# A change to a kernel

A Trainium2 kernel in Tile. Each change is traced through the code before it is run; then its result is given, and at the end why.

## The inputs

From the reference program:

~~~python
D_MODEL = 1024
BATCH = 1
SEQ = 128
DEPTH = 2
DEC_BATCH = 1
DEC_SEQ = 512
PAST_LEN = 128
GRID_W = 64
N_AB = (DEPTH + 1) // 2
N_CD = DEPTH // 2
N_MOD = 9
D_FF = 2816
NORM_EPS = 1e-6
SHORT_CONV = 3
A_HEAD = 64
A_HEADS = 8
A_WIDTH = A_HEADS * A_HEAD
A_DECAY_LORA = 64
A_ICLR_LORA = 64
A_GATE_LORA = 128
A_GN_EPS = 64e-5
A_SPLITS = (A_WIDTH, 2 * A_WIDTH, 3 * A_WIDTH, 3 * A_WIDTH + 2 * A_DECAY_LORA, 3 * A_WIDTH + 2 * A_DECAY_LORA + 2 * A_ICLR_LORA)
A_COLS = A_SPLITS[-1] + A_GATE_LORA
B_HEADS = 4
B_DK = 128
B_DV = 128
B_WIDTH = B_HEADS * B_DV
B_CHUNK = 64
B_COLS = 4 * B_WIDTH + 4 * B_HEADS
AB_COLS = A_COLS + B_COLS
C_HEADS = 8
C_Q_RANK = 384
C_KV_RANK = 256
C_NOPE = 64
C_ROPE = 32
C_V = 64
C_WIDTH = C_HEADS * C_V
C_COLS = C_Q_RANK + C_KV_RANK + C_ROPE
ROPE_BASE = 10000.0
Q_BLOCK = 128
D_WIDTH = 512
D_ORDER = 2
D_BANDS = 16
D_EMB = 1 + 2 * D_BANDS
D_FILTER_HIDDEN = 64
D_DECAY_TARGET = 1e-2
D_FAST_PCT = 0.3
D_SLOW_PCT = 1.5
~~~

The reference program's inputs, by name, type and shape:

~~~text
x_prompt: float32 [1, 128, 1024]
x_sample: float32 [1, 512, 1024]
state_rwkv: float32 [1, 1, 2, 8, 64, 64]
state_gdn: float32 [1, 1, 2, 4, 128, 128]
cache_ckv: float32 [1, 1, 128, 256]
cache_kpe: float32 [1, 1, 128, 32]
c: float32 [1, 1024]
c_ctx: float32 [1024]
w_mod: float32 [2, 1024, 9216]
b_mod: float32 [2, 9216]
norm_ffn1: float32 [2, 1024]
norm_mix: float32 [2, 1024]
norm_ffn2: float32 [2, 1024]
ffn1_w_gu: float32 [2, 1024, 5632]
ffn1_w_down: float32 [2, 2816, 1024]
ffn2_w_gu: float32 [2, 1024, 5632]
ffn2_w_down: float32 [2, 2816, 1024]
w_out: float32 [2, 1024, 1024]
ab_w_in: float32 [1, 1024, 3984]
rwkv_mu: float32 [1, 1920]
rwkv_w0: float32 [1, 2, 512]
rwkv_w_up: float32 [1, 2, 64, 512]
rwkv_a0: float32 [1, 2, 512]
rwkv_a_up: float32 [1, 2, 64, 512]
rwkv_g_up: float32 [1, 128, 512]
rwkv_k_k: float32 [1, 512]
rwkv_k_a: float32 [1, 512]
rwkv_r_k: float32 [1, 8, 64]
rwkv_ln_w: float32 [1, 512]
rwkv_ln_b: float32 [1, 512]
gdn_conv: float32 [1, 3, 1536]
gdn_a_log: float32 [1, 2, 4]
gdn_dt_bias: float32 [1, 2, 4]
gdn_norm: float32 [1, 128]
cd_w_in: float32 [1, 1024, 2208]
mla_q_norm: float32 [1, 384]
mla_w_uq: float32 [1, 384, 768]
mla_kv_norm: float32 [1, 256]
mla_w_ukv: float32 [1, 256, 1024]
hy_conv: float32 [1, 3, 1536]
hy_w1: float32 [1, 33, 64]
hy_b1: float32 [1, 64]
hy_w2: float32 [1, 64, 64]
hy_b2: float32 [1, 64]
hy_w3: float32 [1, 64, 2048]
hy_freq: float32 [1, 2, 64]
hy_bias: float32 [1, 2, 512]
final_norm: float32 [1024]
~~~

## The kernel

This version passes the check below. Parts that the changes do not touch are left out, as marked.

~~~python
import math
import numpy as np
import concourse.bass as bass
import concourse.tile as tile
from concourse import mybir
F32 = mybir.dt.float32
F32R = mybir.dt.float32r
AF = mybir.ActivationFunctionType
ALU = mybir.AluOpType
PSUM = bass.MemoryType.PSUM
DRAM = bass.MemoryType.DRAM
P = 128
# ... lines 13 to 16 left out
H = T // 2
KD = D // P
# ... lines 19 to 21 left out
NG = 5
# ... lines 23 to 26 left out
NSB = 7
# ... lines 28 to 30 left out
HID = ("hidh0", "hidl0", "hidh1", "hidl1")
# ... lines 32 to 34 left out
CH = 64
NCH = T // CH
# ... lines 37 to 41 left out
def _field(name, n, at=[0]):
# ... lines 43 to 51 left out
def _cfield(name, n, at=[0]):
# ... lines 53 to 70 left out
    two = lambda m: np.concatenate([m, m], 0).astype(f)
# ... lines 72 to 90 left out
def _hyena_consts():
# ... lines 92 to 94 left out
    for L, order in ((LP, np.arange(LP)), (LS, _evenodd())):
# ... lines 96 to 98 left out
        lin = np.append(f(1e-4) * (f(1) - step) + f(15) * step, f(15)).astype(f)
        ang = f(2.0 * math.pi / L) * t[:, None] * lin
        feats.append(np.concatenate([tn[:, None], np.cos(ang), -np.sin(ang)], 1).astype(f)[order].T)
        lo, hi = math.log(1e-2) / 1.5, math.log(1e-2) / 0.3
        step = np.arange(511, dtype=f) / f(511)
        deltas = np.abs(np.append(f(lo) * (f(1) - step) + f(hi) * step, f(hi)).astype(f))
        win.append(np.exp(-tn[:, None] * deltas).astype(f)[order])
# ... lines 106 to 127 left out
def _pack(i):
# ... lines 129 to 138 left out
        at, n = COLS[name]
        cols[:, at:at + n] = np.asarray(a).reshape(n, P).T
    def rows(name, a, where):
        at, n = COLS[name]
# ... lines 143 to 166 left out
    gate = np.full(P, -1)
    for s in range(2):
        for d in range(2):
            for hh in range(4):
                gate[64 * s + 32 * d + hh] = base + 2048 + 8 * d + 4 * s + hh
    lst = [gate]
    for hh in range(4):
# ... lines 174 to 218 left out
class K:
    def __init__(self, tc, I, O):
        self.tc, self.nc, self.I, self.O = tc, tc.nc, I, O
# ... lines 222 to 236 left out
    def t(self, pool, shape, tag, dt=F32, bufs=None):
        bufs = self.bufs.setdefault((id(pool), tag), bufs)
        kw = {} if bufs is None else {"bufs": bufs}
        return pool.tile(shape, dt, tag=tag, name=self.name(tag), **kw)
    def mm(self, out, lhsT, rhs, start=True, stop=True):
        self.nc.tensor.matmul(out=out, lhsT=lhsT, rhs=rhs, start=start, stop=stop)
    def ps(self, tag="mm"):
        return self.psum.tile([P, 512], F32, tag=tag, name=self.name("ps"), bufs=self.tags[tag])
    def col(self, name, j=0, rows=slice(None)):
        at, n = COLS[name]
        return self.cols[rows, at + j:at + j + 1]
    def con(self, name):
        at, n = CONST[name]
        return self.const[:, at:at + n]
    def mark(self, what):
        self.marks.append((self.n, what))
    def fetch(self):
        while self.bg and self.steps and len(self.fetched) < (self.mbufs + 1) // 4:
            self.steps -= 1
            key, load, use = self.bg.pop(0)
            self.fetched.append((key, load(), use))
# ... lines 258 to 265 left out
    def settle(self):
        if self.turn is not None:
# ... lines 268 to 277 left out
        nc, I = self.nc, self.I
# ... lines 279 to 304 left out
    def banks(self, **tags):
        if self.psum is not None:
# ... lines 307 to 310 left out
    def open_x(self, src):
        self.xp = self.pool(self.name("xp"), reuse_waits="tile")
        self.x = [self.t(self.xp, [P, KD, H], f"x{c}") for c in range(2)]
        if src is not None:
            self.load_x(src)
        self.np = self.pool(self.name("np"), bufs=2, reuse_waits="tile")
    def load_x(self, src, halves=(0, 1)):
        for c in halves:
# ... lines 319 to 328 left out
    def mod_items(self, l, j):
# ... lines 330 to 333 left out
        at = {}
        def load(k):
            def go():
                out = []
                for kk in (k, k + 1):
                    for c in range(0, D, 2 * W):
                        w = self.t(self.mp, [P, 2 * W], "wmod", bufs=self.mbufs)
                        nc.sync.dma_start(out=w, in_=self.I["wmod"][l, j, kk, :, c:c + 2 * W])
                        out.append(w)
# ... lines 343 to 355 left out
        def fin():
            r = self.t(self.np, [P, H], "nsq")[:, :W]
            nc.scalar.copy(out=r, in_=at["q"][:, :W])
# ... lines 359 to 373 left out
        at, n = COLS[gname]
# ... lines 375 to 379 left out
    def load_split(self, ap, k, m=P, to=None):
        nc = self.nc
        w = self.t(self.wp, [P, KD, P], "wr", bufs=NWR)[:, :k, :m]
        if to is None:
# ... lines 384 to 386 left out
        nc.scalar.copy(out=wh, in_=w)
        nc.vector.tensor_sub(out=wl, in0=w, in1=wh.bitcast(F32))
        return wh, wl
    def split(self, hi, lo, x):
        self.nc.scalar.copy(out=hi, in_=x)
        self.nc.vector.tensor_sub(out=lo, in0=x, in1=hi.bitcast(F32))
    def mm3(self, out, w, x, k, c0=0, n=H, order=None):
        last = 3 * k - 1
        i = 0
        for kk in order or range(k):
            for a, b in ((w[0], x[0]), (w[0], x[1]), (w[1], x[0])):
                self.mm(out, a[:, kk], b[:, kk, c0:c0 + n], start=i == 0, stop=i == last)
                i += 1
    def start_norm(self, l=None, j=None, gname=None, keep=False):
        if not keep:
            self.nacc, self.nr = [None, None], [None, None]
        if l is None:
# ... lines 404 to 416 left out
    def stat_end(self, c, tag="mm"):
# ... lines 418 to 421 left out
        nc.scalar.activation(out=r, in_=q[:, :H], func=AF.Sqrt, scale=1.0 / D, bias=self.eps)
        nc.vector.reciprocal(out=r, in_=r)
    def finish_norm(self, tag="mm", ks=range(KD), raw=None):
        if self.nr[1] is None:
# ... lines 426 to 428 left out
    def modulate(self, c, k, raw=None):
        nc = self.nc
        r = self.nr[c]
        if self.h is None:
            x = self.x[c]
            nc.vector.scalar_tensor_tensor(out=x[:, k], in0=x[:, k], scalar=self.col("fin", k), in1=r, op0=ALU.mult, op1=ALU.mult)
            if k % 2 == 1:
                nc.sync.dma_start(out=self.O["y"][c, :, k - 1:k + 1], in_=x[:, k - 1:k + 1])
            return
        xn = self.t(self.np, [P, H], "nx" if raw is None or k % 2 else "nsq", bufs=None if raw is not None and k % 2 == 0 else NX)
# ... lines 439 to 441 left out
        for cond, a, b in self.spans(c):
            A, B = self.nA[:, cond, k:k + 1], self.nB[:, cond, k:k + 1]
            nc.vector.scalar_tensor_tensor(out=xn[:, a:b], in0=self.x[c][:, k, a:b], scalar=A, in1=r[:, a:b], op0=ALU.mult, op1=ALU.mult)
            if raw:
                nc.scalar.activation(out=raw[k // (KD // 2)][:, k % (KD // 2), a:b], in_=xn[:, a:b], func=AF.Identity, bias=B)
                continue
            nc.scalar.activation(out=xn[:, a:b], in_=xn[:, a:b], func=AF.Identity, bias=B)
        if raw is None:
            nc.scalar.copy(out=hi, in_=xn)
            (nc.vector if c else nc.gpsimd).tensor_tensor(out=lo, in0=xn, in1=hi.bitcast(F32), op=ALU.subtract)
    def residual(self, q, c, d, gate):
        for cond, a, b in self.spans(c):
            self.nc.vector.scalar_tensor_tensor(out=self.x[c][:, d, a:b], in0=q[:, a:b], scalar=gate[:, cond, d:d + 1],
                                                in1=self.x[c][:, d, a:b], op0=ALU.mult, op1=ALU.add)
    def branch(self, weight, x, n, gate, nxt, keep, order=None):
# ... lines 457 to 462 left out
        if nk:
            room = [self.t(pool, [P, KD, H] if cols is None else cols, g, F32R) for g in tags]
            flat = [r.rearrange("p a b -> p (a b)") for r in room]
        for c in range(2):
# ... lines 467 to 469 left out
            for i, d in enumerate(ds):
# ... lines 471 to 479 left out
                self.residual(q, c, d, gate)
# ... lines 481 to 486 left out
        if self.h is None:
            self.finish_norm()
    def quarters(self, fp, room):
# ... lines 490 to 494 left out
        part = [self.t(fp, [P, K2, H], f"b{i}", F32R) for i in range(6)]
        for r, k in ((r0a, top), (r0b, bot)):
            nc.gpsimd.tensor_tensor(out=r, in0=hi0[:, k].bitcast(F32), in1=lo0[:, k].bitcast(F32), op=ALU.add)
        def split(to, r):
            hi = nc.scalar.copy(out=to[0], in_=r)
            lo = v.tensor_sub(out=to[1], in0=r, in1=to[0].bitcast(F32))
            return to, hi, lo
        B = {"11": (hi0[:, top], lo0[:, top]), "21": (hi0[:, bot], lo0[:, bot])}
        self.finish_norm(ks=range(K2), raw=(r1a, r1b))
        hi1, lo1 = self.h[1]
        after = lambda i: self.tc.issue_after(i.ins)
# ... lines 506 to 508 left out
        B["t1"], hi, lo = split(part[:2], r0a)
        with after(hi), after(lo):
# ... lines 511 to 513 left out
            B["t2"], hi, lo = split(part[2:4], r0a)
        with after(hi), after(lo):
            B["t3"], hi, lo = split(part[4:], r1a)
        with after(hi), after(lo):
            B["t4"], hi, lo = split((hi1[:, top], lo1[:, top]), r0b)
            B["22"], hi, lo = split((hi1[:, bot], lo1[:, bot]), r1b)
        return B
    def ffn(self, l, w, nxt):
# ... lines 522 to 525 left out
        gate = self.mods[l, 3 * j + 2]
# ... lines 527 to 538 left out
        def parts(*raws):
            wh, wl = (self.t(self.wp, [P, KD, P], g, F32R) for g in ("wh", "wl"))
            at = 0
            for r, eng in raws:
                n = r.shape[1]
                hi, lo = wh[:, at:at + n], wl[:, at:at + n]
                nc.scalar.copy(out=hi, in_=r)
# ... lines 546 to 553 left out
        def first(f):
# ... lines 555 to 557 left out
            nc.scalar.copy(out=p1, in_=q)
# ... lines 559 to 561 left out
        def strip(f, B, put):
            V, G = nc.vector, nc.gpsimd
            g, a11, a12 = load(f, 0)
            _, a21, a22 = load(f, 1)
            S = [self.t(fp, [P, n, P], f"S{i}") for i, n in enumerate((K2, KD, K2))]
            s1, s2, s3, s4 = S[0], S[1][:, :K2], S[1][:, K2:], S[2]
# ... lines 568 to 577 left out
            (s1, a22), (s2, s3), (s4,) = parts((s1, G), (a22, V)), parts((S[1], V)), parts((s4, G))
            u3, c = (self.t(self.np, [P, H], g, bufs=b) for g, b in (("nsq", None), ("nx", NX)))
            if f not in early:
                p1 = product(a11, B["11"])
                nc.scalar.copy(out=u, in_=p1)
                add(g0, product(a12, B["21"]), u)
            nc.scalar.activation(out=g0, in_=g0, func=AF.Silu)
            p5 = product(s1, B["t1"])
            add(u, product(s2, B["t2"]), u)
            add(u3, product(s3, B["t3"]), u)
            add(c, p5, u3)
            add(u, p5, u)
            add(u3, product(a22, B["t4"]), u3)
            V.tensor_mul(out=u3, in0=u3, in1=g0)
            put(0, u3)
            add(u, product(s4, B["22"]), u)
# ... lines 594 to 596 left out
        for gi, (fa, fb) in enumerate(FGROUPS):
            n = fb - fa
            if gi == 0:
                for f in range(NE):
                    first(f)
                    if f == 0:
                        B = self.quarters(fp, lambda: [self.t(fp, [P, NG, H], g) for g in HID])
            hid = [self.t(fp, [P, NG, H], g, F32R) for g in HID]
            hid = [hid[:2], hid[2:]]
            for f in range(fa, fb):
                strip(f, B, lambda c, s: self.split(hid[c][0][:, f - fa], hid[c][1][:, f - fa], s))
# ... lines 608 to 614 left out
            for d in range(KD):
                ww = self.load_split(wd[d, :, fa:fb], n)
                for c in range(2):
                    q = self.ps()
                    self.mm3(q[:, :H], ww, hid[c], n)
                    self.residual(q, c, d, gate)
# ... lines 621 to 625 left out
        self.branch(lambda d: wd[d, :, fa:fb], hid, n, gate, nxt, (self.hp, ("hh", "hl"), None, KD * H // (n * P)))
        self.flush()
        self.close(fp)
    def padded(self, q, pp):
        nc = self.nc
        nc.scalar.copy(out=pp[:, 1:1 + LP], in_=q[0][:, :LP])
        nc.scalar.copy(out=pp[:, 2 + LP:2 + H], in_=q[0][:, LP:H])
        nc.scalar.copy(out=pp[:, 2 + H:2 + T], in_=q[1][:, :H])
    def pads(self, pool, n):
        out = []
        for i in range(n):
# ... lines 637 to 639 left out
            out.append(pp)
# ... lines 641 to 657 left out
    def rsqrt_cols(self, pool, src, eps, tag="t", scale=1.0):
        nc = self.nc
        r = self.t(pool, [P, T], tag)
        for c in range(2):
            nc.scalar.activation(out=r[:, c * H:c * H + H], in_=src[c][:, :H], func=AF.Sqrt, scale=scale, bias=eps)
        nc.vector.reciprocal(out=r, in_=r)
        return r
    def both(self, lhsT, rhs, tag="mx"):
# ... lines 666 to 674 left out
    def spread(self, r, wide, tag):
        n = T // P
        self.nc.scalar.copy(out=wide.rearrange("p (c t) -> p c t", t=CH), in_=r.unsqueeze(2).broadcast_to([P, 2 * n, CH]))
        for a in range(0, n, 4):
# ... lines 679 to 682 left out
            yield slice(P * a, P * b), q[:, :P * (b - a)]
    def invert_blocks(self, eng, L, X, j0, tmp):
        n = 32
        np_, nj = X.shape[:2]
        for s in range(j0, n - 1):
# ... lines 688 to 690 left out
            eng.tensor_tensor(out=tm, in0=L[s // 16][:, s % 16, t].unsqueeze(1).broadcast_to([np_, a, b]),
                              in1=X[:, :a, s].unsqueeze(2).broadcast_to([np_, a, b]), op=ALU.mult)
            eng.tensor_tensor(out=X[:, :a, t], in0=X[:, :a, t], in1=tm, op=ALU.subtract)
# ... lines 694 to 699 left out
    def in_proj0(self, h, first):
        nc, I = self.nc, self.I
# ... lines 702 to 705 left out
        at, n = COLS["mu"]
# ... lines 707 to 710 left out
        def gate():
            q = self.strip(I["abg"][0], h)
            o = self.t(ip, [P, T], "o", bufs=2)
            for c in range(2):
                nc.scalar.copy(out=o[:, c * H:c * H + H], in_=q[c][:, :H])
# ... lines 716 to 730 left out
        def shift(i, mi, func=None):
            q = first[i] if i < 2 else self.strip(I["abr"][i], h)
# ... lines 733 to 737 left out
            for a, b, g in ((0, LP, 0), (LP, T, 1)):
                nc.scalar.activation(out=o[:, a:b], in_=p[:, a + 1 + g:b + 1 + g], func=AF.Copy, scale=omu[:, mi:mi + 1])
                nc.vector.scalar_tensor_tensor(out=o[:, a:b], in0=nb[:, a + g:b + g], scalar=hmu[:, mi:mi + 1],
                                               in1=o[:, a:b], op0=ALU.mult, op1=ALU.add)
            if func is not None:
# ... lines 743 to 753 left out
        gate()
# ... lines 755 to 760 left out
    def conv3(self, p, w, out):
        nc = self.nc
        for a, b, g in ((0, LP, 0), (LP, T, 1)):
            o = out[:, a:b]
            a, b = a + g, b + g
            nc.scalar.activation(out=o, in_=p[:, a + 1:b + 1], func=AF.Copy, scale=w[1])
            nc.vector.scalar_tensor_tensor(out=o, in0=p[:, a:b], scalar=w[0], in1=o, op0=ALU.mult, op1=ALU.add)
            nc.vector.scalar_tensor_tensor(out=o, in0=p[:, a + 2:b + 2], scalar=w[2], in1=o, op0=ALU.mult, op1=ALU.add)
    def mixers0(self, h):
        nc, I = self.nc, self.I
        self.banks(mm=4, ma=3, mt=1)
        self.mark("in0")
        first = self.early([I["abr"][0], I["abr"][1]], h, "mt")
# ... lines 774 to 776 left out
        rest = self.in_proj0(h, first)
# ... lines 778 to 809 left out
        self.banks(ma=2, mt=1, mj=1, mc=2, mg=2)
# ... lines 811 to 814 left out
        for i in range(NZ):
            z = self.t(self.rt, [P, 2, 2, P], f"Z{i}"), self.t(self.rt, [P, 2, P], f"B{i}")
            for a in z:
                nc.gpsimd.memset(a, 0.0)
            self.zeroed.append(z)
        self.halves, self.zi2 = [[[self.t(self.rt, [P, P], f"h{i}{j}{k}") for k in range(3)] for j in range(2)] for i in range(2)], 0
        for a in [a for i in self.halves for j in i for a in j]:
            nc.gpsimd.memset(a, 0.0)
        self.tc.swap_default_side()
        sets.append(self.pool("set2", bufs=1, reuse_waits="tile"))
        self.tc.swap_default_side()
        run = {}
        def advance(now, n):
# ... lines 828 to 831 left out
            while left:
                for i in list(left):
                    self.mark(f"C{i}")
                    r = next(run[i], False)
                    if r is not None:
                        left[i] -= 1
                        if r is False or not left[i]:
# ... lines 839 to 867 left out
        at, n = COLS["k_a"]
# ... lines 869 to 872 left out
    def rwkv_prep(self, hp, xp):
        nc, I, ra = self.nc, self.I, self.ar
# ... lines 875 to 883 left out
        nc.scalar.activation(out=sq, in_=k, func=AF.Square, scale=kc)
# ... lines 885 to 898 left out
        L = self.t(xp, [P, 2 * NCH, CH], "L")
        eG = self.t(xp, [P, 2, NCH], "eG")
        sa = []
        for d in range(2):
# ... lines 903 to 909 left out
            sa.append((sig, a))
        PQ, ks = [], []
        for d in range(2):
            pt, qt = sa[d]
            rd = (lambda x: ch(x)) if d == 0 else (lambda x: ch(x)[:, :, ::-1])
            G = self.w()
            nc.vector.tensor_tensor_scan(out=G, data0=self.reset, data1=pt, initial=0.0, op0=ALU.mult, op1=ALU.add)
            nc.gpsimd.tensor_tensor(out=pt, in0=G, in1=pt, op=ALU.subtract)
            nc.scalar.activation(out=pt, in_=pt, func=AF.Exp, scale=-KAPPA)
# ... lines 919 to 921 left out
            nc.scalar.activation(out=rt, in_=G, func=AF.Exp, scale=-KAPPA)
# ... lines 923 to 925 left out
            nc.scalar.activation(out=G, in_=G, func=AF.Exp, scale=KAPPA)
            kd = self.t(ra, [P, T], "kd", bufs=2)
            nc.scalar.activation(out=kd, in_=qt, func=AF.Identity, scale=self.col("k_a", hp), bias=self.oka[:, hp:hp + 1])
# ... lines 929 to 932 left out
            PQ.append((ch(pt), ch(qt)))
            ks.append((kd, G))
# ... lines 935 to 939 left out
        def late():
# ... lines 941 to 943 left out
            for c0 in range(0, NCH, n):
                qs = [self.ps("ma"), self.ps("ma")]
                for i in range(n):
                    for d in range(2):
                        for hh, q in enumerate(qs):
                            hr = slice(64 * hh, 64 * hh + 64)
                            self.mm(q[64 * d:64 * d + 64, CH * i:CH * i + CH], PQ[d][1][hr, c0 + i], PQ[d][0][hr, c0 + i])
                for hh, q in enumerate(qs):
                    g = NCH * hh + c0
# ... lines 953 to 963 left out
    def inverses(self, R, G):
        nc, ra = self.nc, self.ar
        NP = NCH // 2
        RL, LT = R["L"], G["LT"]
# ... lines 968 to 974 left out
        for b in range(2):
            for u in range(2):
                nc.sync.dma_start(out=rv(dr[0])[b, u], in_=RL[quad(1 - u, b), :, cb(b)])
                for e in range(2):
                    nc.sync.dma_start(out=gv(dr[0], e)[b, u], in_=LT[quad(u, b), e, :, cb(b)])
        iv = lambda shape: self.t(ra, shape, "iv", bufs=4)
        L = [iv([nb, 16, 32]) for _ in range(2)]
# ... lines 982 to 990 left out
        for j0, nj, eng in ((0, NPOOL, nc.gpsimd), (NPOOL, 32 - NPOOL, nc.vector)):
            X = self.t(ra, [nb, nj, 32], f"X{j0}")
            flat = X.rearrange("p a b -> p (a b)")
            nc.gpsimd.memset(flat, 0.0)
            nc.gpsimd.memset(flat[:, j0::33], 1.0)
            self.invert_blocks(eng, L, X, j0, self.t(ra, [nb, 192], "inv", bufs=2))
            nc.sync.dma_start(out=dr[1][:, j0:j0 + nj], in_=X)
            xs.append((X, j0, eng))
        for i in range(2):
            xt = iv([nb, 16, 32])
            for X, j0, eng in xs:
                eng.tensor_copy(out=xt[:, :, j0:j0 + X.shape[1]], in_=X.rearrange("p s t -> p t s")[:, 16 * i:16 * i + 16])
            nc.sync.dma_start(out=dr[2][:, 16 * i:16 * i + 16], in_=xt)
        yield
        rn = iv([P, 2 * NCH, 32])
        gn = self.t(ra, [P, NP, 32], "gn")
        for b in range(2):
            for u in range(2):
                nc.sync.dma_start(out=RL[quad(1 - u, b), :, cb(b)], in_=rv(dr[1])[b, u])
                for e in range(2):
                    nc.sync.dma_start(out=LT[quad(u, b), e, :, cb(b)], in_=gv(dr[2 - e], e)[b, u])
# ... lines 1012 to 1018 left out
        for d in range(2):
# ... lines 1020 to 1023 left out
            for u in range(2):
                hi = quad(u, 1)
                nc.scalar.activation(out=zr[hi, NCH * d:NCH * d + NCH], in_=qv(qr[d], hi, NCH), func=AF.Copy, scale=-1.0)
        for c in range(NP):
            for e in range(2):
                for z in range(2):
                    lo, hi = quad(z, 1 - e), quad(z, e)
                    self.mm(qv(qg, hi, NP)[:, c], LT[lo, e, c, cb(e)], gn[lo, c])
        nc.scalar.activation(out=zg, in_=qv(qg, slice(None), NP), func=AF.Copy, scale=-1.0)
# ... lines 1033 to 1040 left out
        for c in range(NP):
            for e in range(2):
                for z in range(2):
                    lo, hi = quad(z, 1 - e), quad(z, e)
                    self.mm(qv(qg, lo, NP, 32 * NP)[:, c], zg[hi, c], LT[hi, e, c, cb(e)])
        for e in range(2):
            for z in range(2):
                lo = quad(z, 1 - e)
                nc.vector.tensor_copy(out=LT[lo, e, :, cb(e)], in_=qv(qg, lo, NP, 32 * NP))
        yield
    def chunks(self, i, R, G, ys):
        nc, I, rt = self.nc, self.I, self.rt
        S = [None, self.t(rt, [P, 2, CH], "S", bufs=NSB)]
        nc.sync.dma_start(out=S[1], in_=I["srw"][:, i].rearrange("d p v -> p d v"))
# ... lines 1055 to 1058 left out
        G["O"] = self.t(G["gp"], [P, NCH // 2, P], "O")
        for s in range(NCH - PCH):
            sets = [[(W, 1, self.gdn_step(G, PCH + s, NCH - 1 - s, W[1], s < (NCH - PCH) // 2)),
                     (S, 1, self.rwkv_step(R, y, PCH + s, NCH - 1 - s, S[1], s < (NCH - PCH) // 2))]]
            if s < PCH:
                sets.append([(W, 0, self.gdn_step(G, s, PCH - 1 - s, W[0], s < PCH // 2)),
                             (S, 0, self.rwkv_step(R, y, s, PCH - 1 - s, S[0], s < PCH // 2))])
            for runs in sets:
                while runs:
                    for run in list(runs):
                        to, j, steps = run
                        r = next(steps, False)
                        if r is False:
                            runs.remove(run)
                        elif r is not None:
                            to[j] = r
                    yield
            if s == PCH - 1:
                nc.sync.dma_start(out=self.O["s_rwkv"][:, i].rearrange("d p v -> p d v"), in_=S[0])
                for d in range(2):
                    nc.sync.dma_start(out=self.O["s_gdn"][d, i], in_=W[0][d])
            yield True
    def rwkv_step(self, X, ys, c0, c1, S, first):
        nc, rt = self.nc, self.rt
        ZD, XD, XT, eG = [X[n] for n in ("ZD", "XD", "L", "eG")]
        ident = self.con("ident")
        pair = slice(c0, NCH + c1 + 1, NCH + c1 - c0)
        hrs = [slice(64 * hh, 64 * hh + 64) for hh in range(2)]
        dc = [(0, c0), (1, c1)]
        XV = self.t(rt, [P, 2, P + CH], "XV", bufs=NXV)
        nc.sync.dma_start(out=XV, in_=XD[:, pair])
        XS, VS = XV[:, :, :P], XV[:, :, P:]
        Z, B = self.zeroed[self.zi % len(self.zeroed)]
        self.zi += 1
        for hh, hr in enumerate(hrs):
            nc.sync.dma_start(out=Z[hr, :, hh], in_=ZD[hr, pair])
        at, _ = CONST["rmask"]
        mask = self.const[:, at:at + P].unsqueeze(1).broadcast_to([P, 4, P])
        AT = self.t(rt, [P, 2, 2, P], "AT", bufs=3)
        q = self.ps("mj")
        for d, c in dc:
            self.mm(q[:, 2 * P * d:2 * P * d + 2 * P], XS[:, d], Z[:, d].rearrange("p h t -> p (h t)"))
        nc.vector.tensor_tensor(out=AT.rearrange("p d h t -> p (d h) t"), in0=q.rearrange("p (e t) -> p e t", e=4), in1=mask, op=ALU.mult)
        E = self.t(rt, [P, 2, P], "E", bufs=3)
        q = self.ps("mj")
        for d, c in dc:
            nc.tensor.transpose(out=q[:, P * d:P * d + P], in_=XS[:, d], identity=ident)
        nc.scalar.copy(out=E, in_=q[:, :2 * P].rearrange("p (d m) -> p d m", d=2))
        VU = self.t(rt, [P, 2, P], "VU", bufs=3)
        rows = [(d, c, hrs[d], hrs[1 - d]) for d, c in dc]
        for d, hr in enumerate(hrs):
            self.mm(q[hr, 2 * P:3 * P], VS[:, d], ident)
        for d, c, r, u in rows:
            nc.scalar.copy(out=VU[r, d], in_=q[r, 2 * P:3 * P])
# ... lines 1113 to 1124 stand in the diff
        q = self.ps("mc")
        for hh, hr, d, c, r, u in turns:
            self.mm(q[u, hr], XT[:, NCH * hh + c], B[:, d, hr])
        for d, c, r, u in rows:
            nc.scalar.activation(out=VU[u, d], in_=q[u, :P], func=AF.Copy, scale=-1.0)
        S2 = self.t(rt, [P, 2, CH], "S", bufs=NSB)
        for d, c in dc:
            yield
            q = self.ps("mc")
            for hr in hrs:
                self.mm(q[hr, :CH], E[:, d, hr], VU[:, d, hr])
            e = eG[:, d, c:c + 1]
            if S is None:
                nc.vector.tensor_scalar(out=S2[:, d], in0=q[:, :CH], scalar1=e, scalar2=None, op0=ALU.mult)
            else:
                Se = self.t(rt, [P, CH], "Se", bufs=4)
                nc.scalar.activation(out=Se, in_=S[:, d], func=AF.Copy, scale=e)
                nc.vector.scalar_tensor_tensor(out=S2[:, d], in0=q[:, :CH], scalar=e, in1=Se, op0=ALU.mult, op1=ALU.add)
        yield
        q = self.ps("mc")
        for d, c in dc:
            outs = [(q[hr, CH * d:CH * d + CH], hh, hr) for hh, hr in enumerate(hrs)]
            if S is not None:
                for o, hh, hr in outs:
                    self.mm(o, S[:, d], Z[:, d, hh, CH:], stop=False)
            for o, hh, hr in outs:
                self.mm(o, VU[:, d, hr], AT[:, d, hh, CH:], start=S is None)
        for d, c in dc:
            to, x = ys[:, CH * c:CH * c + CH], q[:, CH * d:CH * d + CH]
            x = x if d == 0 else x[:, ::-1]
            if first:
                nc.scalar.copy(out=to, in_=x)
            else:
                nc.vector.tensor_tensor(out=to, in0=to, in1=x, op=ALU.add)
        yield S2
    def rwkv_tail(self, hp, ys, X):
# ... lines 1161 to 1169 left out
        nc.scalar.activation(out=n2, in_=self.head_sums(sq, "mt"), func=AF.Sqrt, scale=1.0 / CH, bias=self.geps)
# ... lines 1171 to 1173 left out
        nc.scalar.activation(out=ys, in_=ys, func=AF.Identity, scale=self.col("ln_w", hp), bias=self.col("ln_b", hp))
        b2 = self.t(self.rt, [P, T], "tt", bufs=3)
        nc.sync.dma_start(out=b2, in_=X["b2"])
# ... lines 1177 to 1186 left out
    def gdn_gates(self):
        nc, gp = self.nc, self.ar
        NP = NCH // 2
# ... lines 1190 to 1199 left out
        nc.scalar.activation(out=sp, in_=sp, func=AF.Exp, scale=-1.0)
        one = self.t(gp, [P, 1], "one")
# ... lines 1202 to 1209 left out
        T_ = lambda n, k=8: self.t(gp, [P, NP, k], n)
# ... lines 1211 to 1223 left out
        eGl = self.t(gp, [P, 8, NCH], "eGl")
# ... lines 1225 to 1228 left out
        nc.sync.dma_start(out=eGl, in_=gl.rearrange("d h c -> (d h) c").unsqueeze(0).broadcast_to([P, 8, NCH]))
        eG, ko, nG, sG = T_("eGt"), T_("ko"), T_("nG"), T_("sG")
        for z in range(2):
            rr = slice(64 * z, 64 * z + 64)
            for d in range(2):
                nc.vector.tensor_tensor(out=ko[rr, :, 4 * d:4 * d + 4], in0=eGl[rr, 4 * d:4 * d + 4, z::2].rearrange("p h c -> p c h"),
                                        in1=gt[rr, :, 4 * d:4 * d + 4], op=ALU.subtract)
        nc.scalar.activation(out=ko, in_=ko, func=AF.Exp)
        nc.scalar.activation(out=eGl, in_=eGl, func=AF.Exp)
        nc.scalar.activation(out=eG, in_=gt, func=AF.Exp)
        nc.vector.tensor_scalar(out=nG, in0=eG, scalar1=-1.0, scalar2=None, op0=ALU.mult)
        for z in range(2):
            nc.vector.tensor_copy(out=sG[64 - 64 * z:128 - 64 * z], in_=eG[64 * z:64 * z + 64])
        bS, kS = [self.t(gp, [P, NCH, 4], n) for n in ("bS", "kS")]
        self.by_step(bS, bt[:, :, 0:4], bt[:, :, 4:8])
        self.by_step(kS, ko[:, :, 0:4], ko[:, :, 4:8])
        self.gate = dict(gt=gt, bt=bt, eGl=eGl, nG=nG, sG=sG, bS=bS, kS=kS)
    def by_step(self, out, fw, bw):
        nc = self.nc
        NP = NCH // 2
# ... lines 1249 to 1253 left out
    def gdn_prep(self, hh, gp):
        nc, ra, gate = self.nc, self.ar, self.gate
        ident, ones = self.con("ident"), self.con("ones")
        NP = NCH // 2
        KQ = self.t(gp, [P, NCH, 2, CH], "KQ")
        v, k = self.gw(), self.gw()
        src = lambda j: self.pd[16 + 4 * hh + j]
        for z in range(2):
            for j in range(2):
                nc.sync.dma_start(out=KQ[:, z::2, z if j else 1 - z], in_=src(j).rearrange("p (c z t) -> z p c t", z=2, t=CH)[z])
# ... lines 1264 to 1266 left out
        Vt, Kt = self.t(gp, [P, NP, P], "Vt"), self.t(gp, [P, NP, P], "Kt")
        turn = lambda q, i, x: nc.tensor.transpose(out=q[:, P * i:P * i + P], in_=x, identity=ident)
        flat = KQ.rearrange("p c a t -> p (c a t)")
        for g, m in ((0, 4), (4, 1)):
            for j in range(2):
# ... lines 1272 to 1275 left out
                if j:
                    nc.scalar.copy(out=Kt[:, g:g + m], in_=q[:, :m * P].rearrange("p (c m) -> p c m", c=m))
# ... lines 1278 to 1284 left out
        nc.scalar.activation(out=rq0, in_=rs[:, :NP], func=AF.Sqrt, scale=1.0 / P)
# ... lines 1286 to 1289 left out
        bS, kS = self.t(gp, [P, NCH], "bSh"), self.t(gp, [P, NCH], "kSh")
        for d in range(2):
            nc.gpsimd.tensor_tensor(out=bk[:, 1 - d], in0=gate["bt"][:, :, 4 * d + hh], in1=rk, op=ALU.mult)
        rS = self.t(gp, [P, NCH], "rS")
        self.by_step(rS, rk, rk)
        nc.gpsimd.tensor_tensor(out=bS, in0=rS, in1=gate["bS"][:, :, hh], op=ALU.mult)
        nc.gpsimd.tensor_tensor(out=kS, in0=bS, in1=gate["kS"][:, :, hh], op=ALU.mult)
        for g, m in ((0, 4), (4, 1)):
# ... lines 1298 to 1301 left out
            nc.vector.tensor_tensor(out=Vt[:, g:g + m], in0=qv, in1=nk[:, g:g + m].unsqueeze(2).broadcast_to([P, m, P]), op=ALU.mult)
        kkq = self.gw([P, 2, NP, CH])
        kk, kq = kkq[:, 0], kkq[:, 1]
        at, _ = CONST["offd"]
        offd = self.const[:, at:at + CH].unsqueeze(1)
        for g, m in ((0, 4), (4, 1)):
            q = self.ps("mt")
            for i in range(2 * m):
                z = i % 2
                rhs = KQ[:, 2 * g + i] if z == 0 else KQ[:, 2 * g + i, ::-1]
                self.mm(q[64 * z:64 * z + 64, P * (i // 2):P * (i // 2) + P], KQ[:, 2 * g + i, z], rhs)
            qv = q[:, :m * P].rearrange("p (c j t) -> p c j t", c=m, j=2)
            nc.vector.tensor_tensor(out=kk[:, g:g + m], in0=qv[:, :, 0], in1=offd.broadcast_to([P, m, CH]), op=ALU.mult)
            nc.scalar.copy(out=kq[:, g:g + m], in_=qv[:, :, 1])
        Gb = self.gw([P, 2, NP, CH])
        for z in range(2):
            for d in range(2):
                nc.sync.dma_start(out=Gb[64 * z:64 * z + 64, 1 - d], in_=self.gd[d, hh, :, z].unsqueeze(0).broadcast_to([64, NP, CH]))
        at, _ = CONST["gneg"]
        gm = self.gw([P, 2, NP, CH])
        for d in range(2):
            for c in range(NP):
                nc.vector.scalar_tensor_tensor(out=gm[:, 1 - d, c], in0=Gb[:, 1 - d, c], scalar=gate["gt"][:, c, 4 * d + hh:4 * d + hh + 1],
                                               in1=self.const[:, at + CH * d:at + CH * d + CH], op0=ALU.subtract, op1=ALU.min)
        nc.scalar.activation(out=gm, in_=gm, func=AF.Exp)
        AQ, LT = self.t(gp, [P, 2, NP, CH], "AQ"), self.t(gp, [P, 2, NP, CH], "LT")
        kb = self.gw([P, 2, NP, CH])
        b2 = lambda x: x.unsqueeze(1).broadcast_to([P, 2, NP, CH])
        for e in range(2):
            nc.gpsimd.tensor_tensor(out=kb[:, e], in0=kk, in1=bk[:, e].unsqueeze(2).broadcast_to([P, NP, CH]), op=ALU.mult)
        nc.vector.tensor_tensor(out=LT, in0=kb, in1=gm, op=ALU.mult)
        nc.vector.tensor_tensor(out=AQ, in0=gm, in1=b2(kq), op=ALU.mult)
        return dict(KQ=KQ, Vt=Vt, Kt=Kt, AQ=AQ, LT=LT, gp=gp, rq=rq, bS=bS, kS=kS, hh=hh)
    def gdn_step(self, X, c0, c1, S, first):
        nc, rt, gate = self.nc, self.rt, self.gate
        KQ, Vt, Kt, AQ, LT, O = [X[n] for n in ("KQ", "Vt", "Kt", "AQ", "LT", "O")]
        hh = X["hh"]
        half = lambda z: slice(64 * z, 64 * z + 64)
        dcs = [(d, c, c // 2, half(c % 2), half(1 - c % 2), 4 * d + hh) for d, c in ((0, c0), (1, c1))]
        have = S[0] is not None
# ... lines 1342 to 1389 stand in the diff
        NP = NCH // 2
        o, rq = X["O"], X["rq"]
        sq = self.t(self.rt, [P, NP, P], "tt", bufs=3)
        ss = self.t(self.rt, [P, NP], "gss", bufs=2)
        for c in range(NP):
            nc.scalar.activation(out=sq[:, c], in_=o[:, c], func=AF.Square, accum_out=ss[:, c:c + 1])
        for _ in range(2):
            nc.gpsimd.tensor_tensor(out=ss, in0=ss, in1=rq, op=ALU.mult)
        nc.scalar.activation(out=ss, in_=ss, func=AF.Sqrt, scale=1.0 / P, bias=self.eps)
        nc.vector.reciprocal(out=ss, in_=ss)
        nc.gpsimd.tensor_tensor(out=ss, in0=ss, in1=rq, op=ALU.mult)
        nc.vector.tensor_tensor(out=o, in0=o, in1=ss.unsqueeze(2).broadcast_to([P, NP, P]), op=ALU.mult)
        z = self.t(self.rt, [P, T], "tt", bufs=3)
        nc.sync.dma_start(out=z, in_=self.pd[19 + 4 * hh])
        for g, m in ((0, 4), (4, 1)):
            q = self.ps("mt")
            for i in range(m):
                nc.tensor.transpose(out=q[:, P * i:P * i + P], in_=o[:, g + i], identity=self.con("ident"))
            qv = q[:, :m * P].rearrange("p (c z t) -> p c z t", c=m, z=2)
            zv = z[:, P * g:P * g + P * m].rearrange("p (c z t) -> p c z t", c=m, z=2)
            for par in range(2):
                nc.vector.scalar_tensor_tensor(out=zv[:, :, par], in0=qv[:, :, 1 - par], scalar=self.col("gnorm"),
                                               in1=zv[:, :, par], op0=ALU.mult, op1=ALU.mult)
        (nc.gpsimd if hh == 3 else nc.sync).dma_start(out=self.mixd[4 + hh], in_=z)
    def small_split(self, pool, ap, k):
        w = self.t(pool, [P, 3, P], "wr")[:, :k]
        out = [self.t(pool, [P, 3, P], g, F32R, bufs=2)[:, :k] for g in ("wh", "wl")]
        self.nc.sync.dma_start(out=w, in_=ap)
        self.split(*out, w)
        return out
    def latents(self, h, first):
        nc, I = self.nc, self.I
# ... lines 1422 to 1429 left out
        def latent(strips, n, gname, put):
            xs = []
            acc = self.t(ap, [P, T], "acc", bufs=2)
            for j in range(n):
                q = first[j] if strips else self.strip(I["cdm"][j], h)
# ... lines 1435 to 1443 left out
                xs.append(x)
            rn = self.rsqrt_cols(ap, self.both(ones, acc), self.eps, scale=1.0 / (P * n))
# ... lines 1446 to 1454 left out
        nc.sync.dma_start(out=self.O["ckv"].rearrange("k p t -> p k t"), in_=ckv[:, :, :LP])
# ... lines 1456 to 1459 left out
        nc.scalar.copy(out=kpe, in_=q[0][:32, :LP])
        nc.sync.dma_start(out=self.O["kpe"], in_=kpe)
# ... lines 1462 to 1472 left out
        for kt in range(TK // P):
# ... lines 1474 to 1480 left out
            nc.scalar.copy(out=V[:, kt], in_=q)
        self.close(ap)
    def heads(self, ap):
        nc, I = self.nc, self.I
# ... lines 1485 to 1487 left out
        scale = 96.0 ** -0.5
        kt, qt, om, PT, S = {}, {}, {}, {}, {}
        def project(hh):
            if hh % 2 == 0:
# ... lines 1492 to 1495 left out
                for c in range(2):
                    q = self.ps()
                    self.mm3(q[:, :TK // 2], wk, (ch, cl), 2, c * (TK // 2), TK // 2)
                    for e in range(2):
                        nc.scalar.copy(out=kt[hh + e][:64, c * (TK // 2):(c + 1) * (TK // 2)], in_=q[64 * e:64 * e + 64, :TK // 2])
# ... lines 1501 to 1503 left out
            for c in range(2):
# ... lines 1505 to 1507 left out
                nc.scalar.copy(out=o[:64, cs], in_=q[:64, :H])
# ... lines 1509 to 1511 left out
        def softmax(hh, qi):
# ... lines 1513 to 1517 left out
            for i, (k0, n) in enumerate(keys):
                self.mm(ss[i][:, :n], qt[hh][:96, P * qi:P * qi + P], kt[hh][:96, k0:k0 + n])
                nc.vector.tensor_reduce(out=mx[:, i:i + 1], in_=ss[i][:, :n], axis=mybir.AxisListType.X, op=ALU.max)
            if len(keys) > 1:
                nc.vector.tensor_tensor(out=mx[:, :1], in0=mx[:, :1], in1=mx[:, 1:], op=ALU.max)
            nc.vector.tensor_scalar(out=mx[:, :1], in0=mx[:, :1], scalar1=-scale, scalar2=None, op0=ALU.mult)
            pr = S[hh, qi] = self.t(ap, [P, 2 * H], "pr", bufs=2)
            for i, (k0, n) in enumerate(keys):
                nc.scalar.activation(out=pr[:, i * H:i * H + n], in_=ss[i][:, :n], func=AF.Exp, scale=scale, bias=mx[:, :1],
# ... lines 1527 to 1531 left out
        def values(hh, qi):
            e = hh % 2
            rows = slice(64 * e, 64 * e + 64)
            pr = S.pop((hh, qi))
            if qi == 0:
# ... lines 1537 to 1542 left out
                nc.scalar.copy(out=pt, in_=q[:, :P])
                q = self.ps("tr")
                self.mm(q[rows, :P], V[:, 0, 64 * hh:64 * hh + 64], pt)
                nc.scalar.copy(out=om[hh // 2][rows, :P], in_=q[rows, :P])
# ... lines 1547 to 1553 left out
            if qi == 4 and e == 1:
# ... lines 1555 to 1558 left out
                nc.scalar.copy(out=om[hh // 2][:, P:], in_=q)
# ... lines 1560 to 1563 left out
        for i, (hh, qi) in enumerate(units):
# ... lines 1565 to 1569 left out
            if qi == 4:
                yield
    def filters(self):
        nc, I = self.nc, self.I
# ... lines 1574 to 1590 left out
        for i in range(2):
# ... lines 1592 to 1609 left out
            if i == 0:
                yield
                load2("hw3")
                load("win")
        yield
# ... lines 1615 to 1617 left out
        for o in range(2):
# ... lines 1619 to 1622 left out
            for ts in ((0, 3), (1, 4), (2,)):
# ... lines 1624 to 1628 left out
                for t in ts:
                    for d in range(2):
                        nc.vector.tensor_tensor(out=hpm[d][:, t], in0=q[t, d], in1=W["win"][:, t], op=ALU.mult)
                    if t < 2:
# ... lines 1633 to 1635 left out
                        nc.scalar.copy(out=b, in_=a)
                yield
            bias = hb[:, o]
            for cs in range(2):
# ... lines 1640 to 1644 left out
                else:
                    nc.scalar.copy(out=g, in_=q)
                nc.sync.dma_start(out=self.hd[o, 0, cs], in_=g)
                for j in range(2):
# ... lines 1649 to 1655 left out
                    else:
                        nc.scalar.copy(out=e, in_=qe)
# ... lines 1658 to 1665 left out
                    yield
        self.close(fp)
    def hyena_in(self, h, pool):
        nc, I = self.nc, self.I
# ... lines 1670 to 1672 left out
        at, n = COLS["hconv"]
        for i in range(12):
# ... lines 1675 to 1680 left out
            else:
                dst = (zt, xt)[i // 4]
                for g, n in ((0, 4), (4, 1)):
# ... lines 1684 to 1692 left out
                    nc.scalar.copy(out=dst[:, g:g + n, P * (i % 4):P * (i % 4) + P], in_=q[:, :P * n].rearrange("p (t c) -> p t c", t=n))
            yield
    def hyena(self, hp):
        nc, I = self.nc, self.I
# ... lines 1697 to 1713 left out
        def filt(o, g):
            out = []
            for cs in range(2):
                t = B_("H", 4)
                nc.sync.dma_start(out=t, in_=self.hd[o, g, cs])
                out.append(t)
            return out
        for o in range(2):
# ... lines 1722 to 1725 left out
            yield
            Y = []
            for j in range(2):
                EO = {}
                for cs in range(2):
# ... lines 1731 to 1735 left out
                    nc.scalar.copy(out=e, in_=qe)
# ... lines 1737 to 1750 left out
                Y.append(r)
                yield
# ... lines 1753 to 1788 left out
    def dump(self, name):
        if name in self.O:
            for c in range(2):
                self.nc.sync.dma_start(out=self.O[name][c], in_=self.x[c])
    def mods_now(self, l, js, beside=(), x=None):
# ... lines 1794 to 1798 left out
        for i, j in enumerate(js):
# ... lines 1800 to 1805 left out
            if x is not None:
# ... lines 1807 to 1813 left out
    def out_proj(self, l, nxt):
# ... lines 1815 to 1818 left out
        for c in range(2):
# ... lines 1820 to 1825 left out
            mix.append((hi, lo))
# ... lines 1827 to 1832 left out
        self.banks(mm=4, mx=4)
# ... lines 1834 to 1839 left out
        self.banks(mm=8)
# ... lines 1841 to 1856 left out
    def mixers1(self, h):
        self.banks(mm=4, mx=4)
        self.mark("mla")
        first = self.early([self.I["cdm"][3], self.I["cdm"][4]], h, "mx")
        self.l1 = self.pool("l1", bufs=1, reuse_waits="tile")
        self.latents(h, first)
        self.banks(mm=2, sc=4, tr=2)
# ... lines 1864 to 1904 left out
def kernel(**inputs):
# ... lines 1906 to 1909 left out
    I, O = {}, {}
    for n, a in arrays.items():
        I[n] = nc.dram_tensor(f"in_{n}_dram", a.shape, mybir.dt.from_np(a.dtype), kind="ExternalInput").ap()
    for n, shape in OUTS.items():
        O[n] = nc.dram_tensor(f"out_{n}_dram", shape, F32, kind="ExternalOutput").ap()
    with tile.TileContext(nc, schedule_with_timeline_sim=True) as tc:
        K(tc, I, O).run()
    r = _run(nc, [{f"in_{n}_dram": a for n, a in arrays.items()}], core_ids=[0])
    return _unpack({n: r.results[0][f"out_{n}_dram"] for n in OUTS})
~~~

## The check

Each version is built for the chip and then run in the instruction-level simulator with its race detector on. The run must end, and the outputs must be finite and agree with the reference within bounds. A version can fail by a data race, a semaphore race, a deadlock, NaN or inf, wrong values, a read of memory that it has not written, or a refusal by the build. The simulator fills memory that was never written with NaN and refuses most reads of bytes that still belong to an earlier tile. Tile gives a tile its slot at its first write; tiles of one tag take their slots in the order in which the code first writes them, while other ready work may be reordered; a deadlock over slots is found when the kernel is built.

## Change 1, to the kernel above

~~~diff
--- before.py
+++ after.py
@@ -1113,12 +1113,14 @@
         yield
         q = self.ps("mc")
         turns = [(hh, hr) + row for hh, hr in enumerate(hrs) for row in rows]
-        for a in range(0, 4, 2):
-            for hh, hr, d, c, r, u in turns[a:a + 2]:
-                self.mm(q[r, hr], AT[r, d, hh, :CH], VU[r, d, hr], stop=S is None)
-            if S is not None:
-                for hh, hr, d, c, r, u in turns[a:a + 2]:
-                    self.mm(q[r, hr], Z[:, d, hh, :CH], S[:, d], start=False)
+        alone = S is None
+        state = lambda hh, first: [self.mm(q[r, hr], Z[:, d, h, :CH], S[:, d], start=first, stop=not first)
+                                   for h, hr, d, c, r, u in turns if h == hh]
+        within = lambda hh, first: [self.mm(q[r, hr], AT[r, d, h, :CH], VU[r, d, hr], start=first or alone, stop=not first or alone)
+                                    for h, hr, d, c, r, u in turns if h == hh]
+        for part, i, begin in ((state, 0, True), (within, 0, False), (within, 1, True), (state, 1, False)):
+            if part is within or not alone:
+                part(i, begin)
         for d, c, r, u in rows:
             (nc.vector.tensor_copy, nc.scalar.copy)[d](out=B[r, d], in_=q[r, :P])
         yield
@@ -1342,48 +1344,54 @@
         self.zi2 += 1
         mine = self.halves[self.zi2 % 2]
         halves = lambda c: mine[c % 2]
+        q = self.ps("mg")
+        qd = [q[:, :P], q[:, P:2 * P]]
+        qx = q[:, 2 * P:3 * P]
         if have:
             for d, c, cp, r, o, dh in dcs:
                 yield
-                qd = self.ps("mg")[:, :P]
-                self.mm(qd, KQ[:, c].rearrange("p a t -> p (a t)"), S[d])
-                B = halves(c)[0]
-                nc.vector.scalar_tensor_tensor(out=B[r], in0=qd[r], scalar=gate["nG"][r, cp, dh:dh + 1], in1=Vt[r, cp], op0=ALU.mult, op1=ALU.add)
+                self.mm(qd[d], KQ[:, c].rearrange("p a t -> p (a t)"), S[d])
+                nc.vector.scalar_tensor_tensor(out=halves(c)[0][r], in0=qd[d][r], scalar=gate["nG"][r, cp, dh:dh + 1], in1=Vt[r, cp],
+                                               op0=ALU.mult, op1=ALU.add)
+        yield
+        for d, c, cp, r, o, dh in dcs:
+            if have:
+                self.mm(qx[r], LT[:, 1 - d, cp], halves(c)[0])
+            else:
+                self.mm(qx[r], LT[r, 1 - d, cp], Vt[r, cp])
+        for d, c, cp, r, o, dh in dcs:
+            if d == 0:
+                nc.vector.tensor_scalar(out=halves(c)[2][r], in0=qx[r], scalar1=X["kS"][r, c0:c0 + 1], scalar2=None, op0=ALU.mult)
+            else:
+                nc.scalar.activation(out=halves(c)[2][r], in_=qx[r], func=AF.Copy, scale=X["kS"][r, c0:c0 + 1])
+        for d, c, cp, r, o, dh in dcs:
+            nc.scalar.activation(out=halves(c)[1][r], in_=qx[r], func=AF.Copy, scale=X["bS"][r, c0:c0 + 1])
+        if have:
+            for d, c, cp, r, o, dh in dcs:
                 if first:
-                    nc.scalar.activation(out=O[o, cp], in_=qd[o], func=AF.Copy, scale=gate["sG"][o, cp, dh:dh + 1])
+                    nc.scalar.activation(out=O[o, cp], in_=qd[d][o], func=AF.Copy, scale=gate["sG"][o, cp, dh:dh + 1])
                 else:
-                    nc.vector.scalar_tensor_tensor(out=O[o, cp], in0=qd[o], scalar=gate["sG"][o, cp, dh:dh + 1], in1=O[o, cp],
+                    nc.vector.scalar_tensor_tensor(out=O[o, cp], in0=qd[d][o], scalar=gate["sG"][o, cp, dh:dh + 1], in1=O[o, cp],
                                                    op0=ALU.mult, op1=ALU.add)
         yield
         q = self.ps("mg")
-        for d, c, cp, r, o, dh in dcs:
-            if have:
-                self.mm(q[r, :P], LT[:, 1 - d, cp], halves(c)[0])
-            else:
-                self.mm(q[r, :P], LT[r, 1 - d, cp], Vt[r, cp])
-        for d, c, cp, r, o, dh in dcs:
-            if d == 0:
-                nc.vector.tensor_scalar(out=halves(c)[2][r], in0=q[r, :P], scalar1=X["kS"][r, c0:c0 + 1], scalar2=None, op0=ALU.mult)
-            else:
-                nc.scalar.activation(out=halves(c)[2][r], in_=q[r, :P], func=AF.Copy, scale=X["kS"][r, c0:c0 + 1])
-        for d, c, cp, r, o, dh in dcs:
-            nc.scalar.activation(out=halves(c)[1][r], in_=q[r, :P], func=AF.Copy, scale=X["bS"][r, c0:c0 + 1])
         out = []
         for d, c, cp, r, o, dh in dcs:
-            yield
-            q = self.ps("mg")
-            self.mm(q[:, :P], Kt[:, cp], halves(c)[2])
+            self.mm(q[:, P * d:P * d + P], Kt[:, cp], halves(c)[2])
             S2 = self.t(rt, [P, P], "W", bufs=12)
             if have:
-                nc.vector.scalar_tensor_tensor(out=S2, in0=S[d], scalar=gate["eGl"][:, dh, c:c + 1], in1=q[:, :P], op0=ALU.mult, op1=ALU.add)
+                nc.vector.scalar_tensor_tensor(out=S2, in0=S[d], scalar=gate["eGl"][:, dh, c:c + 1], in1=q[:, P * d:P * d + P], op0=ALU.mult, op1=ALU.add)
             else:
-                nc.vector.tensor_copy(out=S2, in_=q[:, :P])
-            self.mm(q[o, P:2 * P], AQ[:, 1 - d, cp], halves(c)[1])
+                nc.vector.tensor_copy(out=S2, in_=q[:, P * d:P * d + P])
+            out.append(S2)
+        yield
+        for d, c, cp, r, o, dh in dcs:
+            self.mm(q[o, 2 * P:3 * P], AQ[:, 1 - d, cp], halves(c)[1])
+        for d, c, cp, r, o, dh in dcs:
             if first and not have:
-                nc.scalar.copy(out=O[o, cp], in_=q[o, P:2 * P])
+                nc.scalar.copy(out=O[o, cp], in_=q[o, 2 * P:3 * P])
             else:
-                nc.vector.tensor_tensor(out=O[o, cp], in0=O[o, cp], in1=q[o, P:2 * P], op=ALU.add)
-            out.append(S2)
+                nc.vector.tensor_tensor(out=O[o, cp], in0=O[o, cp], in1=q[o, 2 * P:3 * P], op=ALU.add)
         yield out
     def gdn_tail(self, hh, X):
         nc = self.nc
~~~

### Trace

1. The hunks.
- Hunk 1, `rwkv_step`: reorders the eight matmuls into one "mc" PSUM tile and changes their `start`/`stop` flags. The regions `q[r, hr]` and operands `AT`, `VU`, `Z`, `S` stay the same.
- Hunk 2a, `gdn_step`: one "mg" tile now holds `qd[0]` (columns 0:128), `qd[1]` (128:256) and `qx` (256:384), across several `yield`s. The `O[o, cp]` update from `qd` moves later.
- Hunk 2b: one more "mg" tile holds both `Kt` products (0:128, 128:256) and the `AQ` products (256:384), across one `yield`. The `S2` tiles of tag "W" are as many as before.

2. Hunk 1, geometry. `turns` is (hh0,d0), (hh0,d1), (hh1,d0), (hh1,d1). `r = hrs[d]` gives partitions 64d:64d+64 and `hr` gives columns 64hh:64hh+64. `q` is `[P, 512]` fp32, one 2 KiB bank. The Trainium skill, "PSUM — Partial Sum Buffer", states that a first-flagged matmul clears the written-bits of the whole bank on the quadrants it writes, leaves the data, and that an unflagged matmul adds where the bit is set and overwrites where it is clear.

3. Hunk 1 with `S` not None. MATMULs start and finish in program order.
- `state(0, True)`: d0 clears quadrants 0-1 and writes columns 0:64; d1 does the same on quadrants 2-3.
- `within(0, False)`: `start=first or alone` is False, bits are set on columns 0:64, both add. Group hh0 is complete.
- `within(1, True)`: start True, clears the bank's bits per half and writes columns 64:128. Columns 0:64 keep their data and get no further matmul.
- `state(1, False)`: adds on columns 64:128, `stop=not first` True.
Does a start fall inside another open group on the same quadrants? No: hh0 closes before hh1 opens, and d0 and d1 lie on different quadrants. Each region holds both terms.

4. Hunk 1 with `S` None. `if part is within or not alone` skips both `state` calls, so `S[:, d]` is never indexed. `within(0)` and `within(1)` run with start and stop True: four single matmuls on disjoint regions, covering all of `q[r, :P]` before the copies into `B`.

5. Hunk 1, row tiles. `within` reads `AT[r, ...]` with K=64: d0 from rows 0:64, d1 from rows 64:128. The PSUM page warns that writes from different row tiles into one bank and quadrant collide. Order: w(0,d0), w(0,d1), w(1,d0), w(1,d1). Row tile 0 writes only partitions 0:64, row tile 64 only 64:128, so the two tiles share no quadrant. The `state` matmuls use all 128 rows and overlap both row groups.

6. Hunk 2, parities. `P // CH` and `for g, m in ((0, 4), (4, 1))` give NP=5, NCH=10; SEQ 128 gives PCH=2. Main calls: s=0 (c0,c1)=(2,9); s=3 (5,6); s=4 (6,5); s=7 (9,2). Prompt calls: (0,1), (1,0). The parities always differ, so the two `r` halves are disjoint and `halves(c)` picks different tiles for d0 and d1.

7. Hunk 2a, values. Every `self.mm` keeps start=stop=True, so each overwrites its own columns and clears only bits. `qd[0]` survives the writes of `qd[1]` and `qx`, since the columns are disjoint. The moved read `qd[d][o]` sits under `if have`, where the full 128 partitions were written. With `have` False, `qd` is untouched and `qx[r]` is written for both halves before it is read; the two K=64 row tiles write their own halves. Each VectorE op has one PSUM input. TensorE, ScalarE and VectorE in one tile are serialised by Tile per bank.

8. Order on `O`. Within a step the `sG` update still comes before the `AQ` add. At s=3, c=5 and 6: d0 writes `O[0:64, 2]`, d1 writes `O[64:128, 3]`, with `first` True (3 < 4). At s=4, d0 (c=6) adds on `O[64:128, 3]` and d1 (c=5) on `O[0:64, 2]`. Each add finds bytes written at s=3. Prompt s=0 copies into `O[:, 0]`, s=1 adds.

9. Slots of "mg". `self.banks(ma=2, mt=1, mj=1, mc=2, mg=2)` gives two. Before, every "mg" tile lived inside one segment between `yield`s. Now tile A is first written in segment 2 (`qd[0]`), last read in segment 4; tile B is first written in segment 5, last read in segment 6. A single `gdn_step` writes A, finishes it, then writes B: one slot suffices. In `chunks`, `for runs in sets` runs the two sets one after the other, each with one `gdn_step`, so one generator keeps at most one "mg" tile open.

10. Several `chunks` generators. `advance` loops `for i in list(left): r = next(run[i], False)`, one segment each in turn. If three `chunks` are interleaved, could three "mg" tiles be open at once in code order? Take X, Y, Z in lockstep: X writes `qd[0]` of A_X, Y of A_Y, Z of A_Z, which needs a third slot. A_X is released after its segment-4 reads, which depend on later matmuls of X. Those matmuls write a tile that already has its slot, and their inputs `KQ`, `S[d]` and `LT` need no new "mg" tile. Other ready work may be reordered, so X can finish A_X ahead of Z's waiting write, unless `halves` ties the two.

11. What could close a cycle is `self.halves`: two sets, taken by `self.zi2 % 2`. With three open steps X and Z share a set. Z's write of `halves(c)[0]` comes in code before X's segment-4 read of it when parities match, which would give X wrong data; but that interleaving of write and read across a `yield` exists in the passing order too, where `B[r]` was written in segments 2-3 and read in segment 4. Two sets serve two open steps without overlap, which equals the two "mg" slots. The new code holds a set for fewer segments: six against seven with `have`. The lines that set how many generators run together (828-831, 839-867) are left out.

12. One shift: `q = self.ps("mg")` is now called in segment 1 but first written in segment 2. The slot comes at the first write, in the order the code writes, so creation order adds no wait. With two open steps, X holds A_X or B_X and Y holds A_Y or B_Y; B_X needs the slot of A_X, whose readers all stand earlier in code. No wait points forward.

13. "W" with `bufs=12`: each step makes two tiles and reads the two earlier states `S[d]` before or at that write. Both new tiles now come in one segment; the live count per chain stays at three, twelve slots cover the main and prompt chains of two generators. No semaphores are written by hand and no pool grows.

14. Weighing. No fault is certain on the printed lines. The possible ones rank: a slot deadlock or stale `halves` if more than two `gdn_step`s are open, then an objection to the reordered groups. The riskiest new access is `within(1, True)` clearing bits in the shared bank, closed by `(within, 0, False)` finishing hh0 first; next is the late read `qd[d][o]`, closed by `qx = q[:, 2 * P:3 * P]` lying on other columns. The forecast is a pass.

Verdict before the run: it passes the check (chance of passing: 80 in 100).

### Result

The version passed the check. It also gave the right result on a Trainium2 chip.

## Why change 1 passed

A near version failed with a data race:

~~~text
PsumBankConflict: PSUM bank conflict (core 0): PE WRITE(ps_1602_9388) and the earlier PE WRITE(ps_1602_9388) both use PSUM bank 3, partitions 64-95, and nothing orders them: the earlier instruction is PE instruction #5154 and engine PE is only synchronized with PE instructions through #5151. PSUM collision: two Tensor Engine matmuls from different row tiles (stationary operands at SBUF partitions 64 and 0, tiling mode 64x64) write the same PSUM bank quadrant (partitions 64-127 and 64-127) without ordering. The PE array runs different row tiles of one tiling mode concurrently; on trn2 this is NRT error 1004 (PSUM_COLLISION) at 4 or more fp32 columns per matmul and silently wrong sums at 1-2 c [cut]
~~~

From that version to this one:

~~~diff
--- before.py
+++ after.py
@@ -1114,10 +1114,12 @@
         q = self.ps("mc")
         turns = [(hh, hr) + row for hh, hr in enumerate(hrs) for row in rows]
-        for a in range(0, 4, 2):
-            for hh, hr, d, c, r, u in turns[a:a + 2]:
-                self.mm(q[r, hr], AT[r, d, hh, :CH], VU[r, d, hr], stop=S is None)
-            if S is not None:
-                for hh, hr, d, c, r, u in turns[a:a + 2]:
-                    self.mm(q[r, hr], Z[hr, d, hh, :CH], S[hr, d], start=False)
+        alone = S is None
+        state = lambda hh, first: [self.mm(q[r, hr], Z[:, d, h, :CH], S[:, d], start=first, stop=not first)
+                                   for h, hr, d, c, r, u in turns if h == hh]
+        within = lambda hh, first: [self.mm(q[r, hr], AT[r, d, h, :CH], VU[r, d, hr], start=first or alone, stop=not first or alone)
+                                    for h, hr, d, c, r, u in turns if h == hh]
+        for part, i, begin in ((state, 0, True), (within, 0, False), (within, 1, True), (state, 1, False)):
+            if part is within or not alone:
+                part(i, begin)
         for d, c, r, u in rows:
             (nc.vector.tensor_copy, nc.scalar.copy)[d](out=B[r, d], in_=q[r, :P])
~~~

The change holds because no two different row tiles of one tiling mode write one bank and quadrant of the "mc" tile. The Trainium skill, "PSUM — Partial Sum Buffer", states that TensorE writes from different row tiles of one tiling mode into one bank and quadrant collide; the message says the same.

The near version sliced the state operands as `Z[hr, d, hh, :CH], S[hr, d]`. The row tile then follows `hh` (partition 0 or 64) while the output `q[r, hr]` follows `d`. For (hh0, d1) the `AT[r, ...]` matmul runs from row 64 and the state matmul from row 0, both into partitions 64:128. That is likely the pair in the message: "stationary operands at SBUF partitions 64 and 0", "partitions 64-127 and 64-127".

The line `self.mm(q[r, hr], Z[:, d, h, :CH], S[:, d], ...)` prevents it, as it did in the kernel before the change. It contracts over all 128 partitions, and `Z` is zero outside `Z[hr, :, hh]` from `nc.gpsimd.memset(a, 0.0)`, so the sum is unchanged. The remaining 64-row matmuls have row tile and output half both equal to `r`.

The flags hold because `(within, 0, False)` closes hh0 before `(within, 1, True)` clears the bank's bits. The printed diff between the versions lies only in `rwkv_step`, so the race is not the `gdn_step` hunk's. Its `qd` and `qx` use disjoint columns.

The trace in hindsight. Steps 3 and 5 decided it; step 5's remark that `state` uses all 128 rows is the line the near version broke.

Step 11: "six against seven with `have`" is false. The old step has five `yield`s before `yield out`, six segments; the new one also has five, six segments. Its claim that a set of `halves` is held for fewer segments falls with it: in both versions the set is in use from segment 2 to segment 6. Step 11 also noted a stale `halves` risk as present in the passing order and left it to left-out lines.

Steps 10 to 13 rested on the left-out number of interleaved generators; step 6 inferred PCH=2. The pass settles the "mg" slot deadlock, the stale `halves` doubt and the "W" count for this schedule; the chip run gave right values as well.

To carry over. When matmuls sharing one PSUM bank are reordered or their operands resliced, list for each the start partition and height of the stationary operand beside the output quadrants, and check that no quadrant is written, without ordering, from two row tiles of one tiling mode at different start partitions. Then check that each `start=True` falls after every group on those quadrants has closed.
